# A change to a kernel

A Trainium2 kernel in Tile for eight cores. Each change is traced through the code before it is run; then its result is given, and at the end why.

## The inputs

From the reference program:

~~~python
D_MODEL = 1024
BATCH = 1
SEQ = 1024
DEPTH = 1
CHUNK = 64
Q_BLOCK = 128
HEAD_DIM = 64
MIX_WIDTH = D_MODEL
A_WIDTH = MIX_WIDTH // 2
B_WIDTH = MIX_WIDTH - A_WIDTH
A_HEADS = A_WIDTH // HEAD_DIM
B_HEADS = B_WIDTH // HEAD_DIM
KV_LATENT = 128
IDX_HEADS = 4
IDX_DIM = 32
TOPK_MAX = 256
NUM_BUCKETS = 32
MAX_DISTANCE = 128
ROPE_BASE = 10000.0
RMS_EPS = 1e-6
GN_EPS = 1e-5
FFN_HIDDEN = ((-(-(8 * D_MODEL) // 3) + 255) // 256) * 256
IN_SIZES = [A_WIDTH, KV_LATENT, IDX_HEADS * IDX_DIM, IDX_DIM, IDX_HEADS,
            B_WIDTH, B_WIDTH, B_WIDTH, B_WIDTH]
IN_WIDTH = sum(IN_SIZES)
IN_OFFSETS = [int(o) for o in np.cumsum(IN_SIZES)[:-1]]
kernel_name = "hybrid_dsa_retention_chunk_causal"
_drawn_inputs = setup_float32
def setup_float32(seed: int = 0) -> dict:
    key = jax.random.key(0)
    ks = jax.random.split(key, 20)
    f32 = jnp.float32
    def nrm(k, shape, fan_in):
        return jax.random.normal(k, shape, f32) * fan_in ** -0.5
    def gain(k, shape):
        return 1.0 + 0.02 * jax.random.normal(k, shape, f32)
    return {
        "x": jax.random.normal(ks[0], (BATCH, SEQ, D_MODEL), f32),
        "norm1_w": gain(ks[1], (DEPTH, D_MODEL)),
        "w_in": nrm(ks[2], (DEPTH, D_MODEL, IN_WIDTH), D_MODEL),
        "q_norm_w": gain(ks[3], (DEPTH, HEAD_DIM)),
        "k_norm_w": gain(ks[4], (DEPTH, HEAD_DIM)),
        "kv_norm_w": gain(ks[5], (DEPTH, KV_LATENT)),
        "w_uk": nrm(ks[6], (DEPTH, KV_LATENT, HEAD_DIM), KV_LATENT),
        "w_uv": nrm(ks[7], (DEPTH, KV_LATENT, HEAD_DIM), KV_LATENT),
        "rel_bias": 0.1 * jax.random.normal(ks[8], (NUM_BUCKETS, A_HEADS), f32),
        "ret_gn_w": gain(ks[9], (DEPTH, B_WIDTH)),
        "ret_gn_b": 0.02 * jax.random.normal(ks[10], (DEPTH, B_WIDTH), f32),
        "w_out": nrm(ks[11], (DEPTH, MIX_WIDTH, D_MODEL), MIX_WIDTH),
        "norm2_w": gain(ks[12], (DEPTH, D_MODEL)),
        "w_gate": nrm(ks[13], (DEPTH, D_MODEL, FFN_HIDDEN), D_MODEL),
        "w_up": nrm(ks[14], (DEPTH, D_MODEL, FFN_HIDDEN), D_MODEL),
        "w_down": nrm(ks[15], (DEPTH, FFN_HIDDEN, D_MODEL), FFN_HIDDEN),
    }
def setup_float32(seed=0):
    import zlib
    import numpy as np
    out = dict(_drawn_inputs(seed))
    spreads = {}
    factors = {'q_norm_w': 8.0,
     'k_norm_w': 8.0,
     'kv_norm_w': 8.0,
     'rel_bias': 8.0,
     'ret_gn_w': 31.586,
     'ret_gn_b': 29.857,
     'norm2_w': 13.065}
    for name, (base, spread) in spreads.items():
        noise = np.random.default_rng([zlib.crc32(name.encode()), seed]).standard_normal(out[name].shape)
        drawn = base * np.exp(spread * noise) if base else spread * noise
        out[name] = __import__('jax').numpy.asarray(drawn.astype(out[name].dtype))
    for name, factor in factors.items():
        out[name] = (out[name] * factor).astype(out[name].dtype)
    return out
def setup_inputs():
    return {k: jnp.asarray(v).astype(jnp.bfloat16) for k, v in setup_float32(0).items()}
~~~

## The kernel

This version passes the check below. Parts that the changes do not touch are left out, as marked.

~~~python
import numpy as np
import ml_dtypes
import concourse.bass as bass
import concourse.tile as tile
from concourse import mybir
A = mybir.AluOpType
F = mybir.ActivationFunctionType
AX = mybir.AxisListType
f32 = mybir.dt.float32
bf16 = mybir.dt.bfloat16
RG = [list(range(8))]
EPS = 1e-6
GN_EPS = 1e-5
NEG = -1.0e30
BAD = -1.0e9
RAMP = 0.9e-24
NPASS = 9
NF = 2816
def input_shard_spec():
    return {"x": (None, ("core_a", "core_b", "hbm"), None)}
def _tables():
    p = np.arange(128)
# ... lines 23 to 26 left out
    per = np.zeros((1024, 144), np.float32)
# ... lines 28 to 49 left out
    ident = np.eye(128)
    i = np.arange(128)
    D = np.zeros((128, 8, 128))
    for h in range(8):
        D[:, h] = np.where(i[None] >= p[:, None], np.exp((i[None] - p[:, None]).clip(0) * lg[h]), 0) / 8.0
    QD = np.zeros((128, 4, 128))
    for pr in range(4):
        QD[:, pr] = np.exp((i[None] + 1) * lg[2 * pr + p // 64][:, None])
    cb = np.concatenate([ident, ident[::-1], D.reshape(128, -1), QD.reshape(128, -1), np.kron(np.eye(2), np.eye(64) - 1 / 64)], 1).astype(ml_dtypes.bfloat16)
# ... lines 59 to 69 left out
def kernel(tc, ins, outs):
    nc = tc.nc
    V, S, G, T, SP = nc.vector, nc.scalar, nc.gpsimd, nc.tensor, nc.sync
# ... lines 73 to 75 left out
    cb_d = nc.inline_tensor(cb_np, name="t_cb")
    oh_d = nc.inline_tensor(oh_np, name="t_oh")
    tb_d = nc.dram_tensor("t_bias", [8, 768], bf16, kind="Internal")
    w_in = ins["w_in"][0].rearrange("(k p) n -> p k n", p=128)
    w_out = ins["w_out"][0].rearrange("(k p) n -> p k n", p=128)
    w_g = ins["w_gate"][0].rearrange("(k p) n -> p k n", p=128)
    w_u = ins["w_up"][0].rearrange("(k p) n -> p k n", p=128)
    w_d = ins["w_down"][0].rearrange("(k p) n -> p k n", p=128)
    def bvec(name, n):
        ap = ins[name]
        return bass.AP(ap.tensor if hasattr(ap, "tensor") else ap, 0, [[0, 128], [1, n]])
    def dep(a, b, sync=True):
        tc.add_manual_dep(
            a.ins, b.ins.name,
            mybir.DependencyInfo(
                mybir.DependencyClass.Sync if sync else mybir.DependencyClass.NoSync,
                mybir.DependencyReason.DATA), reason="order")
    with tc.sbuf_pool(name="wbig", bufs=1) as WP, tc.sbuf_pool(name="per", bufs=1) as P, \
            tc.sbuf_pool(name="wk", bufs=2) as K, tc.psum_pool(name="ps", bufs=1) as PS:
        def pa(name):
            return PS.tile([128, 1024], f32, name=name, tag="A", bufs=2)
        def pb(name, shape, dt=f32):
            return PS.tile(shape, dt, name=name, tag="B", bufs=2)
        def pr_(name, shape, dt=f32):
            return PS.tile(shape, dt, name=name, tag="R", bufs=2)
        NT = [(0, 512), (512, 1024), (1024, 1536), (1536, 2048), (2048, 2560), (2560, 2816)]
        U0 = 45632
        O0 = U0 + 45056
        WIN = WP.tile([128, 8, 2852], bf16, name="WIN", offset=0)
        WOUT = WP.tile([128, 8, 1024], bf16, name="WOUT", offset=O0)
        WU = [WP.tile([128, 8, b - a], bf16, name="WU%d" % i, offset=U0 + i * 8192) for i, (a, b) in enumerate(NT)]
        WG = [WP.tile([128, 8, b - a], bf16, name="WG%d" % i, offset=i * 8192) for i, (a, b) in enumerate(NT)]
        WD = [WP.tile([128, min(4, 22 - 4 * j), 1024], bf16, name="WD%d" % j, offset=(j // 2) * 8192 + (U0 if j % 2 else 0))
              for j in range(6)]
        LB = WP.tile([128, 8, 1024], bf16, name="LB", offset=U0 + 24576)
        PC = [(0, 512), (512, 768), (768, 896), (896, 1024)]
        EVO = [WP.tile([128, 8, b - a], bf16, name="EVO%d" % i, offset=O0 + a * 16) for i, (a, b) in enumerate(PC)]
        with tc.manual_schedule(engines={mybir.EngineType.PE, mybir.EngineType.Activation, mybir.EngineType.DVE, mybir.EngineType.Pool}):
            def rsq(out, in0, add, tmp, n=1):
                V.tensor_scalar(out=tmp, in0=in0, scalar1=add, scalar2=None, op0=A.add)
                G.tensor_tensor(out=out, in0=tmp, in1=mh[:, 0:n], op=A.pow)
            last = [None]
            def ld(out, in_, gate=None):
                d = SP.dma_start(out=out, in_=in_)
                if last[0] is not None:
                    dep(d, last[0], False)
                if gate is not None:
                    dep(d, gate)
                last[0] = d
                return d
            def ldw(src, a, b, gate=None):
                return ld(WIN[:, :, a:b], src[:, :, a:b], gate)
            x = P.tile([128, 1024], bf16, name="x")
            ld(x[:], ins["x"][0])
            cb = P.tile([128, 1920], bf16, name="cb")
            cbi = P.tile([128, 128], bf16, name="cbi")
            S.dma_start(out=cbi[:], in_=cb_d[:, 0:128])
            vec = P.tile([8, 128], bf16, name="vec")
            vec2 = P.tile([9, 128], bf16, name="vec2")
# ... lines 135 to 137 left out
            wz = K.tile([128, 512], bf16, name="wz", tag="pe")
            V.memset(wz[:], 0.0)
            mh = P.tile([128, 8], f32, name="mh")
            V.memset(mh[:], -0.5)
            act0 = P.tile([128, 1], f32, name="act0")
            S.activation(out=act0[:], in_=mh[:, 0:1], func=F.Exp)
            ldw(w_in, 512, 804)
            wkv = P.tile([128, 128], bf16, name="wkv")
# ... lines 146 to 148 left out
            per = P.tile([128, 144], f32, name="per")
            ld(per[:], per_d[bass.ds(pid_sp * 128, 128), :])
            base = K.tile([128, 1024], f32, name="base", tag="sc")
            ld(base[:], base_d[bass.ds(pid_sp * 128, 128), :])
            ldw(w_in, 0, 512)
            knw = P.tile([128, 64], bf16, name="knw")
            ld(knw[:], bvec("k_norm_w", 64))
            rb = P.tile([32, 8], bf16, name="rb")
            ld(rb[:], ins["rel_bias"][:, :])
            oh = K.tile([32, 768], bf16, name="oh", tag="zf2")
            ld(oh[:], oh_d[:, :])
            qnw = P.tile([128, 64], bf16, name="qnw")
# ... lines 161 to 167 left out
            EVIK = P.tile([96, 15, 128], bf16, name="EVIK", tag="evik")
            EVK = P.tile([128, 15, 194], bf16, name="EVK", tag="evk")
            EVU = P.tile([128, 8, 256], bf16, name="EVU", tag="evu")
            ones = P.tile([128, 128], bf16, name="ones")
            G.memset(EVIK[:, 0:7, :], 0.0)
            G.memset(EVK[:, 0:7, :], 0.0)
            skv = P.tile([128, 194], bf16, name="skv")
            kaug = P.tile([128, 128], bf16, name="kaug")
            qaug = P.tile([128, 8, 128], bf16, name="qaug")
# ... lines 177 to 182 left out
            pid0 = P.tile([128, 1], f32, name="pid0")
            V.tensor_copy(out=pid0[:], in_=mh[:, bass.ds(pid_v, 1)])
            tt = P.tile([128, 2 * NPASS + 2], f32, name="tt")
            ab = P.tile([128, 2 * NPASS + 2], f32, name="ab")
            pm2 = P.tile([128, 2 * NPASS], f32, name="pm2")
# ... lines 188 to 194 left out
            junk = K.tile([128, 1024], bf16, name="junk", tag="junk", bufs=1)
            st = P.tile([128, 64], f32, name="st")
# ... lines 197 to 203 left out
            nv = P.tile([128, 8], f32, name="nv")
# ... lines 205 to 210 left out
            hi = [P.tile([128, 2, 128], bf16, name="hi%d" % k) for k in range(4)]
            lo = [P.tile([128, 2, 128], bf16, name="lo%d" % k) for k in range(4)]
            xtfs = [K.tile([128, 2, 128], f32, name="xtf%d" % k, tag=("rt1", "rt2")[k % 2]) for k in range(4)]
            def x_scale(k):
                V.tensor_tensor(out=xtfs[k][:], in0=pxt[k // 2][:, 2 * (k % 2):2 * (k % 2) + 2, :],
                                in1=nv[:, 2 * k:2 * k + 2].unsqueeze(2).to_broadcast([128, 2, 128]), op=A.mult)
                S.copy(out=hi[k][:], in_=xtfs[k][:])
            def x_low(k, e):
                e.tensor_tensor(out=lo[k][:], in0=xtfs[k][:], in1=hi[k][:], op=A.subtract)
# ... lines 220 to 227 left out
            def xs(k, both=True):
                return ([hi[k // 2][:, k % 2, :], lo[k // 2][:, k % 2, :]] if both else [hi[k // 2][:, k % 2, :]])
            pvec2 = pb("pvec2", [128, 9], bf16)
            T.transpose(pvec2[:], vec2[:], ident[0:9, 0:9])
            nv2 = P.tile([128, 9], f32, name="nv2")
# ... lines 233 to 240 left out
            ikaug = P.tile([128, 96], bf16, name="ikaug")
            S.activation(out=ikaug[:, 0:64].rearrange("p (a b) -> p a b", a=2), in_=zi[:, 128:160].unsqueeze(1).to_broadcast([128, 2, 32]),
                         func=F.Copy, scale=rstd)
            cth = P.tile([128, 2, 128], bf16, name="cth")
# ... lines 245 to 247 left out
            csq = P.tile([128, 128], bf16, name="csq")
            S.activation(out=csq[:], in_=pct[:], func=F.Square, scale=128.0 ** -0.5)
            ziq = P.tile([128, 164], f32, name="ziq")
            S.copy(out=ziq[:], in_=zi[:])
            iqaug = P.tile([128, 4, 96], bf16, name="iqaug")
# ... lines 253 to 257 left out
            sik = P.tile([96, 128], bf16, name="sik")
            V.tensor_copy(out=sik[:], in_=pik[:])
            with tc.collective(replica_groups=RG, shared_outs=[EVIK[:], EVK[:]], sems=2) as cc:
                s0, s1_ = cc.sems
                i0 = cc.remote_dma_broadcast_einops(EVIK[:, 7:15, :], sik[:], remote_sem=s0, repeat="R p f -> S p R f")
                trig0 = cc.last_trigger
                pkv = pr_("pkv", [128, 132])
                T.matmul(pkv[:, 128:129], lhsT=csq[:], rhs=ones[:, 0:1], start=True, stop=True)
                T.matmul(pkv[:, 0:128], lhsT=cth[:, 0, :], rhs=wkv[:], start=True, stop=False)
                T.matmul(pkv[:, 0:128], lhsT=cth[:, 1, :], rhs=wkv[:], start=False, stop=True)
                V.tensor_scalar(out=st[:, 4:5], in0=pkv[:, 128:129], scalar1=epsv, scalar2=EPS, op0=A.add, op1=A.mult)
                S.activation(out=junk[:, 128:192], in_=pkv[:, 0:64], func=F.Square, scale=0.125, accum_out=st[:, 6:7])
                rsq(st[:, 8:9], st[:, 6:7], st[:, 4:5], st[:, 14:15])
                rsq(st[:, 5:6], pkv[:, 128:129], epsv, st[:, 13:14])
                V.tensor_tensor(out=iqaug[:, :, 32:64], in0=iqv, in1=iqaug[:, :, 0:32], op=A.subtract)
                def zmm(ps, a, b, both, ks=range(8)):
                    for k in ks:
                        l = xs(k, both)
                        for i, src in enumerate(l):
                            T.matmul(ps, lhsT=src, rhs=WIN[:, k, a:b], start=(k == 0 and i == 0), stop=(k == 7 and i == len(l) - 1))
                zqa = pa("zqa")[:, 0:256]
                zmm(zqa, 0, 256, True, range(0, 4))
                piq = pb("piq", [96, 4, 128], bf16)
                for h in range(4):
                    T.transpose(piq[:, h, :], iqaug[:, h, :], ident)
                zmm(zqa, 0, 256, True, range(4, 8))
                kq = P.tile([128, 64], f32, name="kq")
                V.scalar_tensor_tensor(out=kq[:], in0=knw[:], scalar=0.125, in1=qnw[:], op0=A.mult, op1=A.mult)
                V.scalar_tensor_tensor(out=kaug[:, 1:65], in0=pkv[:, 0:64], scalar=st[:, 8:9], in1=kq[:], op0=A.mult, op1=A.mult)
                V.scalar_tensor_tensor(out=kaug[:, 65:128], in0=pkv[:, 0:63], scalar=st[:, 8:9], in1=kq[:, 0:63], op0=A.mult, op1=A.mult)
                S.activation(out=skv[:, 128:192], in_=pkv[:, 64:128], func=F.Copy, scale=st[:, 5:6])
                pkt = pr_("pkt", [128, 128], bf16)
                T.transpose(pkt[:], kaug[:], ident)
                V.tensor_copy(out=skv[:, 0:128], in_=pkt[:])
                i1 = cc.remote_dma_broadcast_einops(EVK[:, 7:15, :], skv[:], remote_sem=s1_, repeat="R p f -> S p R f")
                trig1 = cc.last_trigger
                cc.wait_inc(s0, i0, acquire=[EVIK[:]])
                cc.wait_inc(s1_, i1, acquire=[EVK[:]])
            iqT = P.tile([96, 4, 128], bf16, name="iqT", tag="iqT")
            S.copy(out=iqT[:], in_=piq[:])
            iw = ziq[:, 160:164]
            iwp = P.tile([128, 8], f32, name="iwp")
            V.tensor_scalar(out=iwp[:, 0:4], in0=iw, scalar1=0.0, scalar2=None, op0=A.max)
            V.tensor_scalar(out=iwp[:, 4:8], in0=iw, scalar1=0.0, scalar2=None, op0=A.min)
            sT_ = K.tile([8, 768], bf16, name="sT_", tag="zf2")
            def bias_row(a):
                pt = pr_("ptb", [8, 384])
                T.matmul(pt[:], lhsT=rb[:], rhs=oh[:, a:a + 384], start=True, stop=True)
                S.copy(out=sT_[:, a:a + 384], in_=pt[:])
            zqf = K.tile([128, 512], f32, name="zqf", tag="zf")
            S.copy(out=zqf[:, 0:256], in_=zqa)
            bias_row(0)
            bias_row(384)
            zqb_ = pb("zqb_", [128, 256])[:]
            zmm(zqb_, 256, 512, True, range(0, 4))
            kbl = ld(WIN[:, 2:8, 1316:1828], w_in[:, 2:8, 1316:1828], trig0)
            ld(tb_d[:, :], sT_[:])
            vbl = ldw(w_in, 1828, 2340, trig0)
            cbl = ld(cb[:], cb_d[:, :], kbl)
            BQ = P.tile([128, 8, 256], bf16, name="BQ")
            BQl = ld(BQ[:], bass.AP(tb_d[:, :].tensor, 0, [[1, 128], [768, 8], [1, 256]]))
            qbl = ldw(w_in, 804, 1316, vbl)
            gbl = ldw(w_in, 2340, 2852, BQl)
            def mult(e, out, in0, in1):
                e.tensor_tensor(out=out, in0=in0, in1=in1, op=A.mult)
            ikw = P.tile([96, 8, 128], bf16, name="ikw", tag="ikw")
            kw = P.tile([128, 8, 128], bf16, name="kw")
            vw = P.tile([128, 8, 66], bf16, name="vw", tag="vw")
            kwf = kw[:].rearrange("p a b -> p (a b)")
            ikwf = ikw[:].rearrange("p a b -> p (a b)")
            ss = P.tile([128, 64], f32, name="ss")
            qs = P.tile([128, 24], f32, name="qs")
            qs2 = P.tile([128, 8], f32, name="qs2")
            junk2_ = P.tile([128, 256], bf16, name="junk2_")
            rh = P.tile([128, 1], f32, name="rh")
            cos = P.tile([128, 96], f32, name="cos")
# ... lines 334 to 337 left out
            V.tensor_copy(out=ikw[:], in_=EVIK[:, bass.ds(pid_v, 8), :])
            scs = [base]
            rls = []
            def score_mm(h):
                pd = pa("pd")
                for c in range(2):
                    T.matmul(pd[:, c * 512:(c + 1) * 512], lhsT=iqT[:, h, :], rhs=ikwf[:, c * 512:(c + 1) * 512], start=True, stop=True)
                rl = K.tile([128, 1024], f32, name="rl", tag="f4")
                S.activation(out=rl[:], in_=pd[:], func=F.Relu, accum_out=st[:, 16 + h:17 + h])
                rls.append(rl)
            def score_acc(h):
                s2t = K.tile([128, 1024], f32, name="s2t", tag="sc")
                V.scalar_tensor_tensor(out=s2t[:], in0=rls[h][:], scalar=iw[:, h:h + 1], in1=scs[-1][:], op0=A.mult, op1=A.add)
                scs.append(s2t)
            def q_square(h):
                V.scalar_tensor_tensor(out=junk[:, h * 64:h * 64 + 64], in0=zqf[:, h * 64:h * 64 + 64], scalar=1.0 / 64,
                                       in1=zqf[:, h * 64:h * 64 + 64], op0=A.mult, op1=A.mult, accum_out=qs[:, h:h + 1])
# ... lines 355 to 358 left out
            zmm(zqb_, 256, 512, True, range(4, 8))
            S.copy(out=zqf[:, 256:512], in_=zqb_)
            score_acc(0)
            score_mm(2)
            for h in range(4, 8):
                S.activation(out=junk2_[:, h * 64 - 256:h * 64 - 192], in_=zqf[:, h * 64:h * 64 + 64], func=F.Square, scale=0.125, accum_out=qs2[:, h:h + 1])
# ... lines 365 to 367 left out
            V.tensor_scalar(out=qs[:, 12:16], in0=qs2[:, 4:8], scalar1=epsv, scalar2=None, op0=A.add)
            G.tensor_tensor(out=qs[:, 16:24], in0=qs[:, 8:16], in1=mh[:, 0:8], op=A.pow)
            score_acc(2)
            gnw = P.tile([128, 512], bf16, name="gnw", tag="gnw")
            ld(gnw[:], bvec("ret_gn_w", 512), gbl)
            gnb = P.tile([128, 512], bf16, name="gnb", tag="gnb")
            gnl = ld(gnb[:], bvec("ret_gn_b", 512), gbl)
            prev = [gbl, gnl]
            def ldc(out, in_):
                prev.append(ld(out, in_, prev[-2]))
            for k in (0, 4):
                ldc(WOUT[:, k:k + 4, :], w_out[:, k:k + 4, :])
            for i in (0, 1, 2, 5):
                ldc(WU[i][:], w_u[:, :, NT[i][0]:NT[i][1]])
            V.scalar_tensor_tensor(out=ss[:, 0:4], in0=st[:, 16:20], scalar=1.0, in1=iwp[:, 0:4], op0=A.mult, op1=A.mult, accum_out=ss[:, 8:9])
            V.scalar_tensor_tensor(out=ss[:, 4:8], in0=st[:, 16:20], scalar=1.0, in1=iwp[:, 4:8], op0=A.mult, op1=A.mult, accum_out=ss[:, 9:10])
            score_acc(3)
# ... lines 385 to 389 left out
            zkf = K.tile([128, 512], f32, name="zkf", tag="zk")
# ... lines 391 to 395 left out
            zvb = P.tile([128, 4, 128], bf16, name="zvb", tag="qdT")
            S.copy(out=zvb[:], in_=zvt[:])
            q1 = K.tile([128, 8, 64], f32, name="q1", tag="zf")
            mult(G, q1[:], zqf[:].rearrange("p (h d) -> p h d", h=8), qs[:, 16:24].unsqueeze(2).to_broadcast([128, 8, 64]))
            S.copy(out=qaug[:, :, 1:65], in_=q1[:])
            G.tensor_copy(out=kw[:], in_=EVK[:, bass.ds(pid_g, 8), 0:128])
            G.tensor_tensor(out=qaug[:, :, 65:128], in0=q1[:, :, 0:63], in1=qaug[:, :, 1:64], op=A.subtract)
# ... lines 403 to 405 left out
            u = K.tile([128, 1024], f32, name="u", tag="f4")
            V.tensor_scalar(out=u[:], in0=sc[:], scalar1=gk, scalar2=ng, op0=A.mult, op1=A.max)
            V.scalar_tensor_tensor(out=nmid, in0=mid, scalar=-1.0, in1=invw, op0=A.mult, op1=A.mult)
            sp = K.tile([128, 1024], f32, name="sp", tag="sc")
            V.scalar_tensor_tensor(out=sp[:], in0=u[:], scalar=0.0, in1=sc[:], op0=A.min, op1=A.add)
            V.tensor_scalar(out=nmid1, in0=nmid, scalar1=1.0, scalar2=None, op0=A.add)
            s16 = P.tile([128, 1024], bf16, name="s16", tag="s16")
            V.tensor_scalar(out=s16[:], in0=sp[:], scalar1=invw, scalar2=nmid, op0=A.mult, op1=A.add)
            nsp = K.tile([128, 1024], f32, name="nsp", tag="f4")
            def rot(zsrc, dst, e):
                zz = zsrc.rearrange("p (h t d) -> p h t d", h=8, t=2)
                t1 = K.tile([128, 512], f32, name="t1", tag="zf2")
                t2 = K.tile([128, 512], f32, name="t2", tag="zf2")
                mult(e, t1[:].rearrange("p (a d) -> p a d", d=32), zsrc.rearrange("p (a d) -> p a d", d=32),
                     cos[:, 0:32].unsqueeze(1).to_broadcast([128, 16, 32]))
                mult(e, t2[:].rearrange("p (h t d) -> p h t d", h=8, t=2), zz[:, :, ::-1, :],
                     cos[:, 32:96].rearrange("p (t d) -> p t d", t=2).unsqueeze(1).to_broadcast([128, 8, 2, 32]))
                e.tensor_tensor(out=dst, in0=t1[:], in1=t2[:], op=A.add)
            def raw(h):
                pl = pa("pl")
                for c in range(2):
                    T.matmul(pl[:, c * 512:(c + 1) * 512], lhsT=qT[h][:], rhs=kwf[:, c * 512:(c + 1) * 512], start=True, stop=(c == 0))
                T.matmul(pl[:, 768:1024], lhsT=flip, rhs=BQ[:, h, :], start=False, stop=True)
                S.copy(out=LB[:, h, :], in_=pl[:])
# ... lines 430 to 432 left out
            vr = P.tile([128, 512], bf16, name="vr", tag="vr")
            S.activation(out=vr[:], in_=pvr[:], func=F.Copy, scale=rstd)
            qT = [P.tile([128, 128], bf16, name="qT%d" % i, tag="qT%d" % i) for i in range(8)]
# ... lines 436 to 440 left out
            krb = P.tile([128, 512], bf16, name="krb", tag="krb")
            rot(zkf[:], krb[:], G)
            kdec = P.tile([128, 512], bf16, name="kdec", tag="kdec")
# ... lines 444 to 446 left out
            zqb = pr_("zqb", [128, 512])
            zmm(zqb[:], 804, 1316, False)
            zqbf = K.tile([128, 512], f32, name="zqbf", tag="zk")
            S.copy(out=zqbf[:], in_=zqb[:])
            ob = P.tile([128, 512], bf16, name="ob", tag="ob")
            qrb = P.tile([128, 512], bf16, name="qrb", tag="qrb")
            rot(zqbf[:], qrb[:], G)
            raw(0)
            raw(1)
# ... lines 456 to 460 left out
            su = P.tile([128, 4, 64], bf16, name="su")
            S.copy(out=su[0:64], in_=pu[0:64, :, 0:64])
            S.copy(out=su[64:128], in_=pu[64:128, :, 64:128])
            with tc.collective(replica_groups=RG, shared_outs=[EVU[:]], sems=1) as cc:
                i2 = cc.remote_dma_broadcast_einops(EVU[:], su[:].rearrange("p a b -> p (a b)"), remote_sem=cc.sems[0], repeat="R p f -> S p R f")
                trig2 = cc.last_trigger
                cc.wait_inc(cc.sems[0], i2, acquire=[EVU[:]])
# ... lines 468 to 476 left out
            ptk = pr_("ptk", [128, 8, 128], bf16)
            for pr in range(4):
                T.transpose(ptk[:, pr, :], krb[:, pr * 128:(pr + 1) * 128], ident)
                T.transpose(ptk[:, 4 + pr, :], qrb[:, pr * 128:(pr + 1) * 128], ident)
            kqT = P.tile([128, 8, 128], bf16, name="kqT", tag="ikw")
            S.copy(out=kqT[:], in_=ptk[:])
            qdT = P.tile([128, 4, 128], bf16, name="qdT", tag="qdT")
            mult(G, qdT[:], kqT[:, 4:8, :], QDt.rearrange("p (a b) -> p a b", a=4))
            mjunk = P.tile([128, 1024], bf16, name="mjunk", tag="mjunk")
# ... lines 486 to 499 left out
            ms = K.tile([128, 1024], f32, name="ms", tag="sc")
            V.scalar_tensor_tensor(out=ms[:], in0=s16[:], scalar=hi_t, in1=nsp[:], op0=A.is_lt, op1=A.mult)
            V.tensor_tensor_reduce(out=ss[:, 36:36 + NPASS], in0=cc_, in1=pen, scale=1.0, scalar=-6.5, op0=A.add, op1=A.max, accum_out=ss[:, 22:23])
            mx8 = P.tile([128, 8], f32, name="mx8")
            V.max(out=mx8[:], in_=ms[:])
            oj = P.tile([128, 8], f32, name="oj")
            V.scalar_tensor_tensor(out=oj[:], in0=per[:, 124:132], scalar=ss[:, 22:23], in1=mx8[:], op0=A.is_equal, op1=A.mult, accum_out=ss[:, 23:24])
            mneg = P.tile([128, 1024], bf16, name="mneg")
            V.tensor_scalar(out=mneg[:], in0=nsp[:], scalar1=ss[:, 23:24], scalar2=NEG, op0=A.is_le, op1=A.mult)
            oa = P.tile([128, 512], bf16, name="oa")
            nmx = P.tile([128, 8], bf16, name="nmx")
            gs = P.tile([128, 40], f32, name="gs")
            pes, pos = [], []
            def rowmax(hs):
                for h in hs:
                    lj = K.tile([128, 1024], bf16, name="lj", tag="junk", bufs=1)
                    V.tensor_tensor_reduce(out=lj[:], in0=LB[:, h, :], in1=mneg[:], scale=1.0, scalar=-3.0e38, op0=A.add, op1=A.max, accum_out=st[:, 48 + h:49 + h])
                h0 = hs[0]
                V.tensor_scalar(out=nmx[:, h0:h0 + len(hs)], in0=st[:, 48 + h0:48 + h0 + len(hs)], scalar1=-1.0, scalar2=None, op0=A.mult)
                pm = (pb if h0 == 0 else pr_)("pm", [1, 2, 128])
                for i, h in enumerate(hs):
                    T.matmul(pm[:, i, :], lhsT=nmx[:, h:h + 1], rhs=ident, start=True, stop=True)
                for i, h in enumerate(hs):
                    S.copy(out=qT[h][0:1, :], in_=pm[:, i, :])
            def logits(h):
                pp = pa("pp")
                for s in range(8):
                    ps = pp[:, s * 128:(s + 1) * 128]
                    T.matmul(ps, lhsT=mneg[:, s * 128:(s + 1) * 128], rhs=ident, start=True, stop=False)
                    if s >= 6:
                        T.matmul(ps, lhsT=BQ[:, h, (s - 6) * 128:(s - 5) * 128], rhs=flip, start=False, stop=False)
                    T.matmul(ps, lhsT=kw[:, s, :], rhs=qT[h][:], start=False, stop=True)
                pe = K.tile([128, 8, 128], bf16, name="pe", tag="pe")
                S.activation(out=pe[:].rearrange("p a b -> p (a b)"), in_=pp[:], func=F.Exp)
                pes.append(pe)
            def pv(h):
                if h % 4 == 0:
                    pos.append(pb("po", [128, 4, 65]))
                for s in range(8):
                    T.matmul(pos[-1][:, h % 4, :], lhsT=pes[h][:, s, :], rhs=vw[:, s, 0:65], start=(s == 0), stop=(s == 7))
            def norm_o(g):
                po = pos[g]
                rc = K.tile([128, 4], f32, name="rc", tag="rc")
                V.reciprocal(out=rc[:], in_=po[:, :, 64])
                V.tensor_tensor(out=oa[:, g * 256:(g + 1) * 256].rearrange("p (h d) -> p h d", h=4), in0=po[:, :, 0:64],
                                in1=rc[:].unsqueeze(2).to_broadcast([128, 4, 64]), op=A.mult)
            rowmax([0])
            rowmax([1])
            logits(0)
            ST = P.tile([128, 16, 128], bf16, name="ST", tag="evk")
            sTf, sTr = ST[:, 0:8, :], ST[:, 8:16, :]
            for i in range(2):
# ... lines 552 to 556 left out
            mult(G, sTr, sTf, Dt.rearrange("p (a c) -> p a c", c=128))
            swu = P.tile([128, 7, 4, 64], bf16, name="swu", tag="evik")
            mult(G, swu[:], EVU[:, 0:7, :].rearrange("p r (a e) -> p r a e", a=4),
                 per[:, 68:96].rearrange("p (r a) -> p r a", r=7).unsqueeze(3).to_broadcast([128, 7, 4, 64]))
# ... lines 561 to 563 left out
            th = K.tile([128, 512], f32, name="th", tag="zf2")
            S.activation(out=th[:], in_=zg[:], func=F.Tanh, scale=rh[:])
            zgh = K.tile([128, 512], f32, name="zgh", tag="zf2")
            S.activation(out=zgh[:], in_=zg[:], func=F.Copy, scale=rh[:])
            sg = K.tile([128, 512], f32, name="sg", tag="zk")
            mult(G, sg[:], th[:], zgh[:])
            sg2 = K.tile([128, 512], f32, name="sg2", tag="zk")
            G.tensor_tensor(out=sg2[:], in0=sg[:], in1=zgh[:], op=A.add)
            sgw = K.tile([128, 512], f32, name="sgw", tag="zf2")
            mult(G, sgw[:], sg2[:], gnw[:])
            sgb = K.tile([128, 512], f32, name="sgb", tag="zf2")
            mult(G, sgb[:], sg2[:], gnb[:])
            logits(2)
            pv(1)
# ... lines 578 to 582 left out
            stt = P.tile([128, 4, 64], bf16, name="stt")
# ... lines 584 to 587 left out
            ys = P.tile([128, 8, 64], f32, name="ys", tag="evu")
            ysq = K.tile([128, 8, 64], f32, name="ysq", tag="zf")
# ... lines 590 to 598 left out
            ysg = K.tile([128, 512], f32, name="ysg", tag="zf")
            mult(G, ysg[:], ys[:].rearrange("p a b -> p (a b)"), sgw[:])
            rowmax([6, 7])
            logits(5)
# ... lines 603 to 607 left out
            oT = [P.tile([128, 4, 128], bf16, name="oT%d" % c, tag="oT%d" % c) for c in range(2)]
            def o_tr(src, c, k0, n):
                pt = pr_("pot", [128, n, 128], bf16)
                for k in range(n):
                    T.transpose(pt[:, k, :], src[:, (k0 + k) * 128:(k0 + k + 1) * 128], ident)
                S.copy(out=oT[c][:, k0:k0 + n, :], in_=pt[:])
# ... lines 614 to 617 left out
            y2 = K.tile([128, 512], f32, name="y2", tag="zf")
# ... lines 619 to 627 left out
            def pxm(c, kk, first=False, last=False):
                for k in kk:
                    T.matmul(px[c][:, 0:512], lhsT=oT[k // 4][:, k % 4, :], rhs=WOUT[:, k, c * 512:(c + 1) * 512],
                             start=(first and k == kk[0]), stop=(last and k == kk[-1]))
# ... lines 632 to 636 left out
            x2 = K.tile([128, 1024], f32, name="x2", tag="sc")
            x2b = P.tile([128, 1024], bf16, name="x2b", tag="s16")
            hT = [P.tile([128, 4, 128], bf16, name="hT%d" % c, tag=("gnb", "vw")[c]) for c in range(2)]
            px2 = []
            for c in range(2):
# ... lines 642 to 646 left out
                if c == 0:
                    pwd = pb("pwd", [128, 512])
                    for i in range(4):
                        T.matmul(pwd[:], lhsT=ident, rhs=WOUT[:, 0, 0:512], start=True, stop=True)
            V.tensor_tensor(out=hT[0][:], in0=px2[0][:], in1=nv2[:, 0:4].unsqueeze(2).to_broadcast([128, 4, 128]), op=A.mult)
            for k in range(4):
                S.activation(out=hT[1][:, k, :], in_=px2[1][:, k, :], func=F.Copy, scale=nv2[:, 4 + k:5 + k])
            junk2 = K.tile([128, 1024], bf16, name="junk2", tag="junk", bufs=1)
# ... lines 655 to 660 left out
            aT = [P.tile([128, 4, 128], bf16, name="aT%d" % i, tag=("krb", "kdec", "vr", "qdT", "iqT", "gnw")[i]) for i in range(6)]
            for i, (a, b) in enumerate(NT):
# ... lines 663 to 670 left out
                if i == 0:
                    dg = K.tile([128, 2, 128], bf16, name="dg", tag="rt1")
                    V.tensor_scalar(out=dg[:, 0, :], in0=ident, scalar1=rstd2, scalar2=None, op0=A.mult)
                    V.scalar_tensor_tensor(out=dg[:, 1, :], in0=ident, scalar=rstd2, in1=dg[:, 0, :], op0=A.mult, op1=A.subtract)
                    pR = PS.tile([128, 128], f32, name="pR", tag="A", bufs=2)
                    for j in range(2):
                        T.matmul(pR[:], lhsT=ones[:], rhs=dg[:, j, :], start=(j == 0), stop=(j == 1))
                    R = P.tile([128, 128], f32, name="R")
                    V.tensor_copy(out=R[:], in_=pR[:])
                Rb = R[:].unsqueeze(1).to_broadcast([128, nb, 128])
                g1 = K.tile([128, 4, 128], f32, name="g1", tag="zf")
                V.tensor_tensor(out=g1[:, 0:nb, :], in0=pg[:, 0:nb, :], in1=Rb, op=A.mult)
                sl_ = K.tile([128, 4, 128], f32, name="sl_", tag="zf2")
                S.activation(out=sl_[:, 0:nb, :], in_=g1[:, 0:nb, :], func=F.Silu)
                slr = K.tile([128, 4, 128], f32, name="slr", tag="zk")
# ... lines 686 to 691 left out
            fin = [P.tile([128, b - a], bf16, name="fin%d" % i, tag=("ob", "fin1", "fin2", "fin3")[i]) for i, (a, b) in enumerate(PC)]
            pf = [PS.tile([128, b - a], f32, name="pf%d" % i, tag=("A", "A", "B", "R")[i], bufs=2) for i, (a, b) in enumerate(PC)]
# ... lines 694 to 708 left out
~~~

## The check

Each version is built for the chip and then run in the instruction-level simulator with its race detector on. The run must end, and the outputs must be finite and agree with the reference within bounds. A version can fail by a data race, a semaphore race, a deadlock, NaN or inf, wrong values, a read of memory that it has not written, or a refusal by the build. The simulator fills memory that was never written with NaN and refuses most reads of bytes that still belong to an earlier tile. Tile gives a tile its slot at its first write; tiles of one tag take their slots in the order in which the code first writes them, while other ready work may be reordered; a deadlock over slots is found when the kernel is built.

## Change 1, to the kernel above

~~~diff
--- before.py
+++ after.py
@@ -171,6 +171,8 @@
             ones = P.tile([128, 128], bf16, name="ones")
             G.memset(EVIK[:, 0:7, :], 0.0)
             G.memset(EVK[:, 0:7, :], 0.0)
+            col1 = tc.collective(replica_groups=RG, shared_outs=[EVIK[:], EVK[:]], sems=2)
+            cc = col1.__enter__()
             skv = P.tile([128, 194], bf16, name="skv")
             kaug = P.tile([128, 128], bf16, name="kaug")
             qaug = P.tile([128, 8, 128], bf16, name="qaug")
@@ -257,44 +259,39 @@
             T.transpose(pik[:], ikaug[:], ident)
             sik = P.tile([96, 128], bf16, name="sik")
             V.tensor_copy(out=sik[:], in_=pik[:])
-            with tc.collective(replica_groups=RG, shared_outs=[EVIK[:], EVK[:]], sems=2) as cc:
-                s0, s1_ = cc.sems
-                i0 = cc.remote_dma_broadcast_einops(EVIK[:, 7:15, :], sik[:], remote_sem=s0, repeat="R p f -> S p R f")
-                trig0 = cc.last_trigger
-                pkv = pr_("pkv", [128, 132])
-                T.matmul(pkv[:, 128:129], lhsT=csq[:], rhs=ones[:, 0:1], start=True, stop=True)
-                T.matmul(pkv[:, 0:128], lhsT=cth[:, 0, :], rhs=wkv[:], start=True, stop=False)
-                T.matmul(pkv[:, 0:128], lhsT=cth[:, 1, :], rhs=wkv[:], start=False, stop=True)
-                V.tensor_scalar(out=st[:, 4:5], in0=pkv[:, 128:129], scalar1=epsv, scalar2=EPS, op0=A.add, op1=A.mult)
-                S.activation(out=junk[:, 128:192], in_=pkv[:, 0:64], func=F.Square, scale=0.125, accum_out=st[:, 6:7])
-                rsq(st[:, 8:9], st[:, 6:7], st[:, 4:5], st[:, 14:15])
-                rsq(st[:, 5:6], pkv[:, 128:129], epsv, st[:, 13:14])
-                V.tensor_tensor(out=iqaug[:, :, 32:64], in0=iqv, in1=iqaug[:, :, 0:32], op=A.subtract)
-                def zmm(ps, a, b, both, ks=range(8)):
-                    for k in ks:
-                        l = xs(k, both)
-                        for i, src in enumerate(l):
-                            T.matmul(ps, lhsT=src, rhs=WIN[:, k, a:b], start=(k == 0 and i == 0), stop=(k == 7 and i == len(l) - 1))
-                zqa = pa("zqa")[:, 0:256]
-                zmm(zqa, 0, 256, True, range(0, 4))
-                piq = pb("piq", [96, 4, 128], bf16)
-                for h in range(4):
-                    T.transpose(piq[:, h, :], iqaug[:, h, :], ident)
-                zmm(zqa, 0, 256, True, range(4, 8))
-                kq = P.tile([128, 64], f32, name="kq")
-                V.scalar_tensor_tensor(out=kq[:], in0=knw[:], scalar=0.125, in1=qnw[:], op0=A.mult, op1=A.mult)
-                V.scalar_tensor_tensor(out=kaug[:, 1:65], in0=pkv[:, 0:64], scalar=st[:, 8:9], in1=kq[:], op0=A.mult, op1=A.mult)
-                V.scalar_tensor_tensor(out=kaug[:, 65:128], in0=pkv[:, 0:63], scalar=st[:, 8:9], in1=kq[:, 0:63], op0=A.mult, op1=A.mult)
-                S.activation(out=skv[:, 128:192], in_=pkv[:, 64:128], func=F.Copy, scale=st[:, 5:6])
-                pkt = pr_("pkt", [128, 128], bf16)
-                T.transpose(pkt[:], kaug[:], ident)
-                V.tensor_copy(out=skv[:, 0:128], in_=pkt[:])
-                i1 = cc.remote_dma_broadcast_einops(EVK[:, 7:15, :], skv[:], remote_sem=s1_, repeat="R p f -> S p R f")
-                trig1 = cc.last_trigger
-                cc.wait_inc(s0, i0, acquire=[EVIK[:]])
-                cc.wait_inc(s1_, i1, acquire=[EVK[:]])
+            s0, s1_ = cc.sems
+            i0 = cc.remote_dma_broadcast_einops(EVIK[:, 7:15, :], sik[:], remote_sem=s0, repeat="R p f -> S p R f")
+            trig0 = cc.last_trigger
+            cc.wait_inc(s0, i0, acquire=[EVIK[:]])
+            pkv = pr_("pkv", [128, 132])
+            T.matmul(pkv[:, 128:129], lhsT=csq[:], rhs=ones[:, 0:1], start=True, stop=True)
+            T.matmul(pkv[:, 0:128], lhsT=cth[:, 0, :], rhs=wkv[:], start=True, stop=False)
+            T.matmul(pkv[:, 0:128], lhsT=cth[:, 1, :], rhs=wkv[:], start=False, stop=True)
+            V.tensor_scalar(out=st[:, 4:5], in0=pkv[:, 128:129], scalar1=epsv, scalar2=EPS, op0=A.add, op1=A.mult)
+            S.activation(out=junk[:, 128:192], in_=pkv[:, 0:64], func=F.Square, scale=0.125, accum_out=st[:, 6:7])
+            rsq(st[:, 8:9], st[:, 6:7], st[:, 4:5], st[:, 14:15])
+            rsq(st[:, 5:6], pkv[:, 128:129], epsv, st[:, 13:14])
+            V.tensor_tensor(out=iqaug[:, :, 32:64], in0=iqv, in1=iqaug[:, :, 0:32], op=A.subtract)
+            def zmm(ps, a, b, both, ks=range(8)):
+                for k in ks:
+                    l = xs(k, both)
+                    for i, src in enumerate(l):
+                        T.matmul(ps, lhsT=src, rhs=WIN[:, k, a:b], start=(k == 0 and i == 0), stop=(k == 7 and i == len(l) - 1))
+            zqa = pa("zqa")[:, 0:256]
+            zmm(zqa, 0, 256, True, range(0, 4))
+            piq = pb("piq", [96, 4, 128], bf16)
+            for h in range(4):
+                T.transpose(piq[:, h, :], iqaug[:, h, :], ident)
+            zmm(zqa, 0, 256, True, range(4, 8))
+            kq = P.tile([128, 64], f32, name="kq")
+            V.scalar_tensor_tensor(out=kq[:], in0=knw[:], scalar=0.125, in1=qnw[:], op0=A.mult, op1=A.mult)
+            V.scalar_tensor_tensor(out=kaug[:, 1:65], in0=pkv[:, 0:64], scalar=st[:, 8:9], in1=kq[:], op0=A.mult, op1=A.mult)
+            V.scalar_tensor_tensor(out=kaug[:, 65:128], in0=pkv[:, 0:63], scalar=st[:, 8:9], in1=kq[:, 0:63], op0=A.mult, op1=A.mult)
+            S.activation(out=skv[:, 128:192], in_=pkv[:, 64:128], func=F.Copy, scale=st[:, 5:6])
             iqT = P.tile([96, 4, 128], bf16, name="iqT", tag="iqT")
             S.copy(out=iqT[:], in_=piq[:])
+            ikw = P.tile([96, 8, 128], bf16, name="ikw", tag="ikw")
+            V.tensor_copy(out=ikw[:], in_=EVIK[:, bass.ds(pid_v, 8), :])
             iw = ziq[:, 160:164]
             iwp = P.tile([128, 8], f32, name="iwp")
             V.tensor_scalar(out=iwp[:, 0:4], in0=iw, scalar1=0.0, scalar2=None, op0=A.max)
@@ -306,21 +303,8 @@
                 S.copy(out=sT_[:, a:a + 384], in_=pt[:])
             zqf = K.tile([128, 512], f32, name="zqf", tag="zf")
             S.copy(out=zqf[:, 0:256], in_=zqa)
-            bias_row(0)
-            bias_row(384)
-            zqb_ = pb("zqb_", [128, 256])[:]
-            zmm(zqb_, 256, 512, True, range(0, 4))
-            kbl = ld(WIN[:, 2:8, 1316:1828], w_in[:, 2:8, 1316:1828], trig0)
-            ld(tb_d[:, :], sT_[:])
-            vbl = ldw(w_in, 1828, 2340, trig0)
-            cbl = ld(cb[:], cb_d[:, :], kbl)
-            BQ = P.tile([128, 8, 256], bf16, name="BQ")
-            BQl = ld(BQ[:], bass.AP(tb_d[:, :].tensor, 0, [[1, 128], [768, 8], [1, 256]]))
-            qbl = ldw(w_in, 804, 1316, vbl)
-            gbl = ldw(w_in, 2340, 2852, BQl)
             def mult(e, out, in0, in1):
                 e.tensor_tensor(out=out, in0=in0, in1=in1, op=A.mult)
-            ikw = P.tile([96, 8, 128], bf16, name="ikw", tag="ikw")
             kw = P.tile([128, 8, 128], bf16, name="kw")
             vw = P.tile([128, 8, 66], bf16, name="vw", tag="vw")
             kwf = kw[:].rearrange("p a b -> p (a b)")
@@ -335,7 +319,6 @@
             V.tensor_scalar(out=cos[:, 32:64], in0=per[:, 32:64], scalar1=rstd, scalar2=-1.0, op0=A.mult, op1=A.mult)
             V.tensor_scalar(out=cos[:, 64:96], in0=per[:, 32:64], scalar1=rstd, scalar2=None, op0=A.mult)
             V.tensor_scalar(out=rh[:], in0=rstd, scalar1=0.5, scalar2=None, op0=A.mult)
-            V.tensor_copy(out=ikw[:], in_=EVIK[:, bass.ds(pid_v, 8), :])
             scs = [base]
             rls = []
             def score_mm(h):
@@ -356,17 +339,36 @@
                 q_square(h)
             score_mm(0)
             score_mm(1)
-            zmm(zqb_, 256, 512, True, range(4, 8))
-            S.copy(out=zqf[:, 256:512], in_=zqb_)
+            pkt = pr_("pkt", [128, 128], bf16)
+            T.transpose(pkt[:], kaug[:], ident)
+            V.tensor_copy(out=skv[:, 0:128], in_=pkt[:])
+            i1 = cc.remote_dma_broadcast_einops(EVK[:, 7:15, :], skv[:], remote_sem=s1_, repeat="R p f -> S p R f")
+            trig1 = cc.last_trigger
+            cc.wait_inc(s1_, i1, acquire=[EVK[:]])
+            col1.__exit__(None, None, None)
+            col2 = tc.collective(replica_groups=RG, shared_outs=[EVU[:]], sems=1)
+            cc2 = col2.__enter__()
+            bias_row(0)
+            bias_row(384)
+            zqb_ = pb("zqb_", [128, 256])[:]
+            zmm(zqb_, 256, 512, True, range(0, 3))
+            kbl = ld(WIN[:, 2:8, 1316:1828], w_in[:, 2:8, 1316:1828], trig0)
+            ld(tb_d[:, :], sT_[:])
+            vbl = ldw(w_in, 1828, 2340, trig0)
+            cbl = ld(cb[:], cb_d[:, :], kbl)
+            BQ = P.tile([128, 8, 256], bf16, name="BQ")
+            BQl = ld(BQ[:], bass.AP(tb_d[:, :].tensor, 0, [[1, 128], [768, 8], [1, 256]]))
+            qbl = ldw(w_in, 804, 1316, vbl)
+            gbl = ldw(w_in, 2340, 2852, BQl)
             score_acc(0)
             score_mm(2)
-            for h in range(4, 8):
-                S.activation(out=junk2_[:, h * 64 - 256:h * 64 - 192], in_=zqf[:, h * 64:h * 64 + 64], func=F.Square, scale=0.125, accum_out=qs2[:, h:h + 1])
+            zmm(zqb_, 256, 512, True, range(3, 8))
             V.tensor_scalar(out=qs[:, 8:12], in0=qs[:, 0:4], scalar1=epsv, scalar2=None, op0=A.add)
             score_acc(1)
             score_mm(3)
-            V.tensor_scalar(out=qs[:, 12:16], in0=qs2[:, 4:8], scalar1=epsv, scalar2=None, op0=A.add)
-            G.tensor_tensor(out=qs[:, 16:24], in0=qs[:, 8:16], in1=mh[:, 0:8], op=A.pow)
+            S.copy(out=zqf[:, 256:512], in_=zqb_)
+            for h in range(4, 8):
+                S.activation(out=junk2_[:, h * 64 - 256:h * 64 - 192], in_=zqf[:, h * 64:h * 64 + 64], func=F.Square, scale=0.125, accum_out=qs2[:, h:h + 1])
             score_acc(2)
             gnw = P.tile([128, 512], bf16, name="gnw", tag="gnw")
             ld(gnw[:], bvec("ret_gn_w", 512), gbl)
@@ -375,12 +377,15 @@
             prev = [gbl, gnl]
             def ldc(out, in_):
                 prev.append(ld(out, in_, prev[-2]))
-            for k in (0, 4):
-                ldc(WOUT[:, k:k + 4, :], w_out[:, k:k + 4, :])
+            for k in (0, 2, 4, 6):
+                ldc(WOUT[:, k:k + 2, :], w_out[:, k:k + 2, :])
             for i in (0, 1, 2, 5):
-                ldc(WU[i][:], w_u[:, :, NT[i][0]:NT[i][1]])
+                for k in (0, 4):
+                    ldc(WU[i][:, k:k + 4, :], w_u[:, k:k + 4, NT[i][0]:NT[i][1]])
             V.scalar_tensor_tensor(out=ss[:, 0:4], in0=st[:, 16:20], scalar=1.0, in1=iwp[:, 0:4], op0=A.mult, op1=A.mult, accum_out=ss[:, 8:9])
             V.scalar_tensor_tensor(out=ss[:, 4:8], in0=st[:, 16:20], scalar=1.0, in1=iwp[:, 4:8], op0=A.mult, op1=A.mult, accum_out=ss[:, 9:10])
+            V.tensor_scalar(out=qs[:, 12:16], in0=qs2[:, 4:8], scalar1=epsv, scalar2=None, op0=A.add)
+            G.tensor_tensor(out=qs[:, 16:24], in0=qs[:, 8:16], in1=mh[:, 0:8], op=A.pow)
             score_acc(3)
             sc = scs[-1]
             V.scalar_tensor_tensor(out=ss[:, 10:14], in0=per[:, 132:136], scalar=ss[:, 8:9], in1=per[:, 140:144], op0=A.mult, op1=A.add)
@@ -398,8 +403,8 @@
             q1 = K.tile([128, 8, 64], f32, name="q1", tag="zf")
             mult(G, q1[:], zqf[:].rearrange("p (h d) -> p h d", h=8), qs[:, 16:24].unsqueeze(2).to_broadcast([128, 8, 64]))
             S.copy(out=qaug[:, :, 1:65], in_=q1[:])
+            G.tensor_tensor(out=qaug[:, :, 65:128], in0=q1[:, :, 0:63], in1=qaug[:, :, 1:64], op=A.subtract)
             G.tensor_copy(out=kw[:], in_=EVK[:, bass.ds(pid_g, 8), 0:128])
-            G.tensor_tensor(out=qaug[:, :, 65:128], in0=q1[:, :, 0:63], in1=qaug[:, :, 1:64], op=A.subtract)
             ng, gk, wid, mid = (ss[:, 14 + i:15 + i] for i in range(4))
             invw, nmid, nmid1 = (ss[:, 18 + i:19 + i] for i in range(3))
             V.reciprocal(out=invw, in_=wid)
@@ -444,6 +449,8 @@
             mult(G, kdec[:].rearrange("p (h d) -> p h d", h=8), krb[:].rearrange("p (h d) -> p h d", h=8),
                  per[:, 100:108].unsqueeze(2).to_broadcast([128, 8, 64]))
             G.tensor_copy(out=vw[:], in_=EVK[:, bass.ds(pid_g, 8), 128:194])
+            raw(0)
+            raw(1)
             zqb = pr_("zqb", [128, 512])
             zmm(zqb[:], 804, 1316, False)
             zqbf = K.tile([128, 512], f32, name="zqbf", tag="zk")
@@ -451,8 +458,6 @@
             ob = P.tile([128, 512], bf16, name="ob", tag="ob")
             qrb = P.tile([128, 512], bf16, name="qrb", tag="qrb")
             rot(zqbf[:], qrb[:], G)
-            raw(0)
-            raw(1)
             S.activation(out=nsp[:], in_=sp[:], func=F.Identity, scale=invw, bias=nmid1)
             raw(2)
             pu = pr_("pu", [128, 4, 128])
@@ -461,10 +466,10 @@
             su = P.tile([128, 4, 64], bf16, name="su")
             S.copy(out=su[0:64], in_=pu[0:64, :, 0:64])
             S.copy(out=su[64:128], in_=pu[64:128, :, 64:128])
-            with tc.collective(replica_groups=RG, shared_outs=[EVU[:]], sems=1) as cc:
-                i2 = cc.remote_dma_broadcast_einops(EVU[:], su[:].rearrange("p a b -> p (a b)"), remote_sem=cc.sems[0], repeat="R p f -> S p R f")
-                trig2 = cc.last_trigger
-                cc.wait_inc(cc.sems[0], i2, acquire=[EVU[:]])
+            i2 = cc2.remote_dma_broadcast_einops(EVU[:], su[:].rearrange("p a b -> p (a b)"), remote_sem=cc2.sems[0], repeat="R p f -> S p R f")
+            trig2 = cc2.last_trigger
+            cc2.wait_inc(cc2.sems[0], i2, acquire=[EVU[:]])
+            col2.__exit__(None, None, None)
             raw(3)
             raw(4)
             zg = pr_("zg", [128, 512])
@@ -474,14 +479,6 @@
             raw(5)
             raw(6)
             raw(7)
-            ptk = pr_("ptk", [128, 8, 128], bf16)
-            for pr in range(4):
-                T.transpose(ptk[:, pr, :], krb[:, pr * 128:(pr + 1) * 128], ident)
-                T.transpose(ptk[:, 4 + pr, :], qrb[:, pr * 128:(pr + 1) * 128], ident)
-            kqT = P.tile([128, 8, 128], bf16, name="kqT", tag="ikw")
-            S.copy(out=kqT[:], in_=ptk[:])
-            qdT = P.tile([128, 4, 128], bf16, name="qdT", tag="qdT")
-            mult(G, qdT[:], kqT[:, 4:8, :], QDt.rearrange("p (a b) -> p a b", a=4))
             mjunk = P.tile([128, 1024], bf16, name="mjunk", tag="mjunk")
             for k in range(NPASS):
                 t = tt[:, k - 1:k] if k else 0.0
@@ -543,24 +540,36 @@
                 V.reciprocal(out=rc[:], in_=po[:, :, 64])
                 V.tensor_tensor(out=oa[:, g * 256:(g + 1) * 256].rearrange("p (h d) -> p h d", h=4), in0=po[:, :, 0:64],
                                 in1=rc[:].unsqueeze(2).to_broadcast([128, 4, 64]), op=A.mult)
-            rowmax([0])
-            rowmax([1])
-            logits(0)
+            swu = P.tile([128, 7, 4, 64], bf16, name="swu", tag="evik")
+            mult(G, swu[:], EVU[:, 0:7, :].rearrange("p r (a e) -> p r a e", a=4),
+                 per[:, 68:96].rearrange("p (r a) -> p r a", r=7).unsqueeze(3).to_broadcast([128, 7, 4, 64]))
             ST = P.tile([128, 16, 128], bf16, name="ST", tag="evk")
             sTf, sTr = ST[:, 0:8, :], ST[:, 8:16, :]
-            for i in range(2):
+            def ret_scores(i):
                 prs = pr_("prs%d" % i, [128, 4, 128])
                 for pr in range(4):
                     sl = slice(64 * i, 64 * i + 64)
                     T.matmul(prs[:, pr, :], lhsT=kqT[sl, pr, :], rhs=kqT[sl, 4 + pr, :], start=True, stop=True)
                 S.copy(out=sTf.rearrange("p (a b) c -> p a b c", b=2)[:, :, i, :], in_=prs[:])
-            mult(G, sTr, sTf, Dt.rearrange("p (a c) -> p a c", c=128))
-            swu = P.tile([128, 7, 4, 64], bf16, name="swu", tag="evik")
-            mult(G, swu[:], EVU[:, 0:7, :].rearrange("p r (a e) -> p r a e", a=4),
-                 per[:, 68:96].rearrange("p (r a) -> p r a", r=7).unsqueeze(3).to_broadcast([128, 7, 4, 64]))
+            rowmax([0])
+            rowmax([1])
+            ptk = pr_("ptk", [128, 8, 128], bf16)
+            for pr in range(4):
+                T.transpose(ptk[:, pr, :], krb[:, pr * 128:(pr + 1) * 128], ident)
+                T.transpose(ptk[:, 4 + pr, :], qrb[:, pr * 128:(pr + 1) * 128], ident)
+            kqT = P.tile([128, 8, 128], bf16, name="kqT", tag="ikw")
+            S.copy(out=kqT[:], in_=ptk[:])
+            qdT = P.tile([128, 4, 128], bf16, name="qdT", tag="qdT")
+            mult(G, qdT[:], kqT[:, 4:8, :], QDt.rearrange("p (a b) -> p a b", a=4))
+            logits(0)
             rowmax([2, 3])
             logits(1)
             pv(0)
+            ret_scores(0)
+            logits(2)
+            pv(1)
+            ret_scores(1)
+            mult(G, sTr, sTf, Dt.rearrange("p (a c) -> p a c", c=128))
             th = K.tile([128, 512], f32, name="th", tag="zf2")
             S.activation(out=th[:], in_=zg[:], func=F.Tanh, scale=rh[:])
             zgh = K.tile([128, 512], f32, name="zgh", tag="zf2")
@@ -573,8 +582,6 @@
             mult(G, sgw[:], sg2[:], gnw[:])
             sgb = K.tile([128, 512], f32, name="sgb", tag="zf2")
             mult(G, sgb[:], sg2[:], gnb[:])
-            logits(2)
-            pv(1)
             logits(3)
             pv(2)
             pst = pr_("pst", [128, 256])
@@ -585,6 +592,7 @@
             rowmax([4, 5])
             logits(4)
             pv(3)
+            logits(5)
             ys = P.tile([128, 8, 64], f32, name="ys", tag="evu")
             ysq = K.tile([128, 8, 64], f32, name="ysq", tag="zf")
             for i in range(2):
@@ -599,7 +607,6 @@
             ysg = K.tile([128, 512], f32, name="ysg", tag="zf")
             mult(G, ysg[:], ys[:].rearrange("p a b -> p (a b)"), sgw[:])
             rowmax([6, 7])
-            logits(5)
             norm_o(0)
             V.tensor_reduce(out=gs[:, 16:24], in_=ysq[:], axis=AX.X, op=A.add)
             rsq(gs[:, 32:40], gs[:, 16:24], GN_EPS, gs[:, 24:32], 8)
@@ -646,11 +653,10 @@
                     T.transpose(px2[c][:, k, :], x2b[:, (4 * c + k) * 128:(4 * c + k + 1) * 128], ident)
                 if c == 0:
                     pwd = pb("pwd", [128, 512])
-                    for i in range(4):
+                    for i in range(2):
                         T.matmul(pwd[:], lhsT=ident, rhs=WOUT[:, 0, 0:512], start=True, stop=True)
             V.tensor_tensor(out=hT[0][:], in0=px2[0][:], in1=nv2[:, 0:4].unsqueeze(2).to_broadcast([128, 4, 128]), op=A.mult)
-            for k in range(4):
-                S.activation(out=hT[1][:, k, :], in_=px2[1][:, k, :], func=F.Copy, scale=nv2[:, 4 + k:5 + k])
+            V.tensor_tensor(out=hT[1][:], in0=px2[1][:], in1=nv2[:, 4:8].unsqueeze(2).to_broadcast([128, 4, 128]), op=A.mult)
             junk2 = K.tile([128, 1024], bf16, name="junk2", tag="junk", bufs=1)
             S.activation(out=junk2[:], in_=x2b[:], func=F.Square, scale=1.0 / 32, accum_out=st[:, 9:10])
             rstd2 = st[:, 11:12]
~~~

### Trace

1. The hunks, in order.
   - `col1 = tc.collective(...)` is entered after the `EVIK` and `EVK` memsets.
   - The `with` block is flattened. `wait_inc(s0...)` follows `i0`, and the `pkt`/`i1` part leaves. The `ikw` copy moves up, while `bias_row`, `zqb_` and the loads move down.
   - After `score_mm(1)` come `pkt`, `skv[:, 0:128]`, `i1`, the `s1_` wait and the exit of `col1`. Then `col2` on `EVU` is entered, followed by the moved loads.
   - `zmm(zqb_)` is split 3/5. The `zqf` upper half, `qs2` and pow move later.
   - `WOUT` loads become four and `WU` loads eight.
   - The `qaug` subtract and the `kw` copy swap; `raw(0)`, `raw(1)` go before `zqb`.
   - `i2` uses `cc2`.
   - `ptk`, `kqT`, `qdT`, `swu`, `prs*`, `logits(2)`, `pv(1)`, `logits(5)` are reordered.
   - The `pwd` loop goes from 4 to 2. `hT[1]` moves to VectorE.

2. Early entry of `col1`. Could a peer write a buffer before its owner has prepared it? The owner's only earlier writes are `G.memset(EVIK[:, 0:7, :], 0.0)` and the same for `EVK`, both above the entry. Remote data goes to `[:, 7:15, :]`, slots disjoint from 0 to 6. Both tiles have their slots by the memset, and nobody reads them before an `acquire`. Disjoint ranges and prior placement settle it.

3. Can the early `s0` wait hang the eight cores? On each core `i0` reads only `sik`, written by `V.tensor_copy(out=sik[:], in_=pik[:])` ahead of it, and the trigger stands before the wait. Whichever engine hosts the wait, all eight sends have been issued without needing another core's data. If Pool hosts it, the two `rsq` calls queue behind it and merely run later. `i1` then needs `kaug`, which needs `st[:, 8:9]`, which needs that `rsq`; the chain runs forward only. `score_mm(0)` and `(1)` now precede `pkt` on TensorE and need `ikw`, hence `i0` from everyone, which no core withholds. No cycle among cores.

4. Semaphores. `s0` is met by `i0` only, `s1_` by `i1` only, and `cc2.sems[0]` by `i2` only. `col1` exits after both of its waits and before `col2` is entered, so the two do not overlap. A core that enters `col2` early has received `i1` from every peer, so every peer has passed its `col1` send. `EVU` has no earlier reader or writer, so declaring it ready early exposes nothing.

5. First bytes of `skv`. `i1` reads all 194 columns: 0:128 come from the `pkt` copy directly above it, and 128:192 from the ScalarE copy left in the early block. Columns 192:194 and `kaug[:, 0]` are set in lines left out and untouched by the diff. `st[:, 5:6]` and `[:, 8:9]` are written before their uses. Tile tracks all of these through the tiles.

6. PSUM tags up to the scores. "A" has two slots: `zqa`, `pd0`, then `pd1` needs `zqa` released by `S.copy(out=zqf[:, 0:256], in_=zqa)`, which stands before `score_mm(0)`. `pd2` follows the Relu of `pd0`. "R" sees `pkv`, `pkt`, `ptb`, `ptb`: `pkv`'s last reader, the `skv` copy, is earlier. "B" has `piq`, then `zqb_`. In SBUF, `rl` (tag "f4", 2 slots) needs `score_acc(0)` before `rl2`; the code has that order.

7. Split accumulation. `range(0, 3)` begins with `k == 0`, i = 0, start true; k = 2 has neither flag. `range(3, 8)` at k = 3 has start false, and k = 7, i = 1 has stop true. Between the halves only `pd` is written. Would its start disturb `zqb_`? The Trainium skill's PSUM page confines a first-matmul clear to the 2 KiB bank it writes, and the two tiles are in separate banks. The sum survives.

8. The `qs` chain. `qs[:, 8:12]` is written before `score_acc(1)`. `S.copy(out=zqf[:, 256:512], in_=zqb_)` comes before the four Square calls, which fill `qs2[:, 4:8]`. `qs[:, 12:16]` reads those, then the GpSimd pow reads `qs[:, 8:16]`, and `q1` reads `16:24`. Producers precede consumers by name; the pow has SBUF operands only.

9. Moved and split loads. `sT_` is filled by both `bias_row` calls before `ld(tb_d...)`, and `BQ` is loaded after it. `kbl`, `vbl`, `qbl`, `gbl` exist before every printed use, and no printed zmm of columns past 804 stands earlier. `ldc` uses `prev[-2]`: the first trip gates on `gbl`, the second on `gnl`, later ones two back. `WOUT` halves 0:2, 2:4, 4:6, 6:8 cover 8; `WU` pieces 0:4, 4:8 cover 8, also for the 256-wide index 5. `LB` occupies U0+24576 to U0+40960 and `WU5` starts at U0+40960, so early `raw` overwrites no weights.

10. `raw(0)` early: `kw` is copied on GpSimd after the `qaug` subtract, `BQ` is loaded, and `qT` is created above; its filling lines are left out but precede this hunk. `u` and `nsp` are untouched by the move.

11. "R" after `zg`, which lives until Tanh and Copy read it. Does one remaining slot suffice? Sequence: `pm` of head 1, `ptk`, `pm` of heads 2 and 3, `prs0`, `prs1`. Each is evacuated by an `S.copy` standing before the next tile's first write. TensorE and ScalarE meet them in the same order, and the prior order likewise passed several tiles around the live `zg`. `ptk` at 8x128 bf16 is 2 KiB, one bank. No slot cycle.

12. `pe` with two slots: `pe2` waits for `pv(0)`, printed before `logits(2)`; `pe5` waits for `pv(3)`, printed directly before `logits(5)`; `rowmax([4, 5])` precedes both. `prs0` between them needs only `kqT`. `ret_scores` is defined above `kqT` but called after its assignment, so the closure resolves.

13. Tag reuse. `swu` ("evik") follows the sole printed `EVIK` read; `ST` ("evk") follows the `kw` and `vw` copies; `kqT` ("ikw") follows all `score_mm`; `qdT` follows `zvb`. `swu` reads `EVU` after the `cc2` acquire. GpSimd meets `swu` then `qdT`.

14. `hT[1]`: one PSUM input `px2[1]`, an SBUF broadcast `nv2[:, 4:8]`, output in SBUF. The VectorE limit of one PSUM tensor input holds, and the product is the same four scales. `pwd` only loses repeated matmuls, its first still having start.

15. The riskiest access is peers' `EVK` and `EVU` traffic under the manually opened collectives; `cc.wait_inc(s1_, i1, acquire=[EVK[:]])` ahead of the `col1` exit, and the `cc2` acquire ahead of `swu`, close it. What remains is builder behaviour about long collectives, which shows no printed fault. The forecast is a pass.

Verdict before the run: it passes the check (chance of passing: 77 in 100).

### Result

The version passed the check.

## Why change 1 passed

A near version failed with a data race:

~~~text
concourse.bass_interp.WorkerRaceCondition: Worker process crashed during simulation: 3 (exit code 1), 5 (exit code 1), 6 (exit code 1), 8 (exit code 1)
Worker 3 raised bass_rust.RaceCondition: Multi-core race on EVIK_169: prior op issued by core 2, current op issued by core 2 (detected on core 2)
READ(EVIK_169) without proper synchronization with prior op WRITE(EVIK_169) that updates collective_0_88 to 6, but this READ only waited on collective_0_88 >= 0.
[cut]
~~~

From that version to this one:

~~~diff
--- before.py
+++ after.py
@@ -263,4 +263,5 @@
             i0 = cc.remote_dma_broadcast_einops(EVIK[:, 7:15, :], sik[:], remote_sem=s0, repeat="R p f -> S p R f")
             trig0 = cc.last_trigger
+            cc.wait_inc(s0, i0, acquire=[EVIK[:]])
             pkv = pr_("pkv", [128, 132])
             T.matmul(pkv[:, 128:129], lhsT=csq[:], rhs=ones[:, 0:1], start=True, stop=True)
@@ -344,5 +345,4 @@
             i1 = cc.remote_dma_broadcast_einops(EVK[:, 7:15, :], skv[:], remote_sem=s1_, repeat="R p f -> S p R f")
             trig1 = cc.last_trigger
-            cc.wait_inc(s0, i0, acquire=[EVIK[:]])
             cc.wait_inc(s1_, i1, acquire=[EVK[:]])
             col1.__exit__(None, None, None)
~~~

The easiest place to break was the moved read `V.tensor_copy(out=ikw[:], in_=EVIK[:, bass.ds(pid_v, 8), :])`. It takes eight consecutive slots starting at the core's index, so it reaches into slots 7 to 14, which the pushes of all eight cores fill.

The reading core's program order does not order those pushes, its own among them: the message names core 2 as issuer of both the WRITE and the READ. Only a count on `s0` shows that they have landed. `cc.wait_inc(s0, i0, acquire=[EVIK[:]])` executes nothing by default. It declares the count, and of this core's reads and writes of `EVIK` only those that come later in the code wait for it.

In the passing version that line stands right after `trig0`, so it precedes the `ikw` copy. In the near version it stands after `i1`, below the copy and below `score_mm(0)` and `score_mm(1)`. The copy was then traced with no declared count. The message says so: a READ of `EVIK_169` waited only on `collective_0_88 >= 0`, while the WRITE updates that semaphore to 6. The message does not quote the instruction; the `ikw` copy is likely, being the one printed read of `EVIK` between the two positions.

For `EVK`, `cc.wait_inc(s1_, i1, acquire=[EVK[:]])` likewise precedes the `kw` and `vw` copies.

On a chip. No chip run of this version is shown, and a pass in the simulator leaves that open.

The trace in hindsight. The forecast was right, but the trace never tested the deciding line. Step 3 asks only whether the early `s0` wait can hang; step 2 touches it with "nobody reads them before an `acquire`", true here, without setting the `ikw` copy against the wait. Step 15 instead ranks `EVK` and `EVU` as riskiest.

Step 3's "If Pool hosts it, the two `rsq` calls queue behind it" describes a case that does not arise: by default the wait runs on no engine and holds none.

Step 11's sequence "`pm` of head 1, `ptk`, `pm` of heads 2 and 3, `prs0`, `prs1`" stands as printed.

The pass settles the open doubt about long collectives for the checker only. Steps 5 and 10 rested partly on left-out lines.

To carry over. When a read of a buffer filled by peers is moved earlier, check that the `cc.wait_inc` naming that buffer in `acquire=` stands before the read in the code, since the declaration covers only later accesses on that core.
